# A change to a kernel

A Trainium2 kernel in Tile. Each change is traced through the code before it is run; then its result is given, and at the end why.

## The reference

~~~python
import math
import jax, jax.numpy as jnp
from jax import lax
import numpy as np
D_MODEL = 1024
BATCH = 1
SEQ = 256
DEPTH = 2
HEAD_DIM = 64
MEM_HEADS = 4
MEM_WIDTH = MEM_HEADS * HEAD_DIM
SB_HEADS = (D_MODEL - MEM_WIDTH) // (2 * HEAD_DIM)
MOBA_HEADS = SB_HEADS
SB_WIDTH = SB_HEADS * HEAD_DIM
MOBA_WIDTH = MOBA_HEADS * HEAD_DIM
MIX_WIDTH = SB_WIDTH + MOBA_WIDTH + MEM_WIDTH
IN_COLS = 4 * SB_WIDTH + 4 * MOBA_WIDTH + 2 * MEM_WIDTH
MEM_LEN = 256
SB_BLOCK = 128
MOBA_BLOCK = 256
MOBA_TOPK = 3
MOBA_Q_CHUNK = 64
ROPE_THETA = 500000.0
ROPE_DIMS = HEAD_DIM // 4
NORM_EPS = 1e-6
NEG_INF = -1e30
kernel_name = "hybrid_stickbreak_moba_memxattn"
def rms_norm(x, g):
    xf = x.astype(jnp.float32)
    y = xf * lax.rsqrt(jnp.mean(xf * xf, axis=-1, keepdims=True) + NORM_EPS)
    return (y * g.astype(jnp.float32)).astype(x.dtype)
def split_heads(t, n_heads):
    b, s, _ = t.shape
    return t.reshape(b, s, n_heads, HEAD_DIM).transpose(0, 2, 1, 3)
def merge_heads(t):
    b, h, s, d = t.shape
    return t.transpose(0, 2, 1, 3).reshape(b, s, h * d)
def partial_rotary(t, pos):
    half = ROPE_DIMS // 2
    inv_freq = jnp.float32(ROPE_THETA) ** (-jnp.arange(half, dtype=jnp.float32) * 2.0 / ROPE_DIMS)
    ang = pos.astype(jnp.float32)[:, None] * inv_freq[None, :]
    cos, sin = jnp.cos(ang), jnp.sin(ang)
    tf = t.astype(jnp.float32)
    x1, x2, rest = tf[..., :half], tf[..., half:ROPE_DIMS], tf[..., ROPE_DIMS:]
    out = jnp.concatenate([x1 * cos - x2 * sin, x2 * cos + x1 * sin, rest], axis=-1)
    return out.astype(t.dtype)
def stick_breaking_attention(q, k, v):
    T = q.shape[2]
    scale = HEAD_DIM ** -0.5
    outs = []
    for i in range(T // SB_BLOCK):
        q0, q1 = i * SB_BLOCK, (i + 1) * SB_BLOCK
        qb = q[:, :, q0:q1]
        kb, vb = k[:, :, :q1], v[:, :, :q1]
        z = jnp.einsum('bhqd,bhkd->bhqk', qb, kb, preferred_element_type=jnp.float32) * scale
        past = jnp.arange(q1)[None, :] < jnp.arange(q0, q1)[:, None]
        log_beta = jax.nn.log_sigmoid(z)
        log_one_minus = jnp.where(past, log_beta - z, 0.0)
        later = lax.cumsum(log_one_minus, axis=3, reverse=True) - log_one_minus
        w = jnp.where(past, jnp.exp(log_beta + later), 0.0)
        outs.append(jnp.einsum('bhqk,bhkd->bhqd', w.astype(v.dtype), vb))
    return jnp.concatenate(outs, axis=2)
def moba_attention(q, k, v):
    B, H, T, dh = q.shape
    n_blk = -(-T // MOBA_BLOCK)
    Tp = n_blk * MOBA_BLOCK
    pad = [(0, 0), (0, 0), (0, Tp - T), (0, 0)]
    kp, vp = jnp.pad(k, pad), jnp.pad(v, pad)
    kblk = kp.reshape(B, H, n_blk, MOBA_BLOCK, dh)
    vblk = vp.reshape(B, H, n_blk, MOBA_BLOCK, dh)
    kmean = jnp.mean(kblk.astype(jnp.float32), axis=3)
    topk = min(MOBA_TOPK, n_blk - 1)
    scale = dh ** -0.5
    bi = jnp.arange(B)[:, None, None, None]
    hi = jnp.arange(H)[None, :, None, None]
    def chunk(ci):
        c0 = ci * MOBA_Q_CHUNK
        qc = lax.dynamic_slice_in_dim(q, c0, MOBA_Q_CHUNK, axis=2)
        t_pos = c0 + jnp.arange(MOBA_Q_CHUNK)
        own = c0 // MOBA_BLOCK
        own_start = own * MOBA_BLOCK
        k_own = lax.dynamic_slice_in_dim(kp, own_start, MOBA_BLOCK, axis=2)
        v_own = lax.dynamic_slice_in_dim(vp, own_start, MOBA_BLOCK, axis=2)
        s_own = jnp.einsum('bhqd,bhkd->bhqk', qc, k_own, preferred_element_type=jnp.float32) * scale
        causal = (own_start + jnp.arange(MOBA_BLOCK))[None, :] <= t_pos[:, None]
        s_own = jnp.where(causal, s_own, NEG_INF)
        if topk > 0:
            gate = jnp.einsum('bhqd,bhnd->bhqn', qc.astype(jnp.float32), kmean)
            gate = jnp.where(jnp.arange(n_blk) < own, gate, -jnp.inf)
            _, sel = lax.top_k(gate, topk)
            sel_valid = sel < own
            k_sel = kblk[bi, hi, sel]
            v_sel = vblk[bi, hi, sel]
            s_sel = jnp.einsum('bhqd,bhqnkd->bhqnk', qc, k_sel, preferred_element_type=jnp.float32) * scale
            s_sel = jnp.where(sel_valid[..., None], s_sel, NEG_INF)
            s_sel = s_sel.reshape(B, H, MOBA_Q_CHUNK, topk * MOBA_BLOCK)
            p = jax.nn.softmax(jnp.concatenate([s_sel, s_own], axis=-1), axis=-1)
            p_sel = p[..., :topk * MOBA_BLOCK].reshape(B, H, MOBA_Q_CHUNK, topk, MOBA_BLOCK)
            p_own = p[..., topk * MOBA_BLOCK:]
            o = (jnp.einsum('bhqnk,bhqnkd->bhqd', p_sel.astype(v.dtype), v_sel)
                 + jnp.einsum('bhqk,bhkd->bhqd', p_own.astype(v.dtype), v_own))
        else:
            p_own = jax.nn.softmax(s_own, axis=-1)
            o = jnp.einsum('bhqk,bhkd->bhqd', p_own.astype(v.dtype), v_own)
        return o
    outs = lax.map(chunk, jnp.arange(T // MOBA_Q_CHUNK))
    return outs.transpose(1, 2, 0, 3, 4).reshape(B, H, T, dh)
def memory_attention(q, mk, mv):
    s = jnp.einsum('bhqd,bhmd->bhqm', q, mk, preferred_element_type=jnp.float32) * (HEAD_DIM ** -0.5)
    p = jax.nn.softmax(s, axis=-1)
    return jnp.einsum('bhqm,bhmd->bhqd', p.astype(mv.dtype), mv)
def setup_inputs(seed: int = 0) -> dict:
    key = jax.random.key(seed)
    ks = jax.random.split(key, 8)
    x = jax.random.normal(ks[0], (BATCH, SEQ, D_MODEL), jnp.float32)
    mem = jax.random.normal(ks[1], (BATCH, MEM_LEN, D_MODEL), jnp.float32)
    norm_g = 1.0 + 0.02 * jax.random.normal(ks[2], (DEPTH, D_MODEL), jnp.float32)
    w_in = jax.random.normal(ks[3], (DEPTH, D_MODEL, IN_COLS), jnp.float32) * D_MODEL ** -0.5
    mem_norm_g = 1.0 + 0.02 * jax.random.normal(ks[4], (DEPTH, D_MODEL), jnp.float32)
    w_mem_kv = jax.random.normal(ks[5], (DEPTH, D_MODEL, 2 * MEM_WIDTH), jnp.float32) * D_MODEL ** -0.5
    w_out = jax.random.normal(ks[6], (DEPTH, MIX_WIDTH, D_MODEL), jnp.float32) * MIX_WIDTH ** -0.5
    final_norm_g = 1.0 + 0.02 * jax.random.normal(ks[7], (D_MODEL,), jnp.float32)
    return {"x": x, "mem": mem, "norm_g": norm_g, "w_in": w_in, "mem_norm_g": mem_norm_g,
            "w_mem_kv": w_mem_kv, "w_out": w_out, "final_norm_g": final_norm_g}
def reference(x, mem, norm_g, w_in, mem_norm_g, w_mem_kv, w_out, final_norm_g):
    T = x.shape[1]
    pos = jnp.arange(T)
    widths = [SB_WIDTH] * 4 + [MOBA_WIDTH] * 4 + [MEM_WIDTH] * 2
    split_at = np.cumsum(widths)[:-1].tolist()
    for layer in range(DEPTH):
        h = rms_norm(x, norm_g[layer])
        proj = jnp.einsum('btd,dc->btc', h, w_in[layer])
        sb_q, sb_k, sb_v, sb_g, mb_q, mb_k, mb_v, mb_g, mem_q, mem_g = jnp.split(proj, split_at, axis=-1)
        o_sb = stick_breaking_attention(split_heads(sb_q, SB_HEADS), split_heads(sb_k, SB_HEADS),
                                        split_heads(sb_v, SB_HEADS))
        o_sb = merge_heads(o_sb) * jax.nn.silu(sb_g)
        q_mb = partial_rotary(split_heads(mb_q, MOBA_HEADS), pos)
        k_mb = partial_rotary(split_heads(mb_k, MOBA_HEADS), pos)
        o_mb = moba_attention(q_mb, k_mb, split_heads(mb_v, MOBA_HEADS))
        o_mb = merge_heads(o_mb) * jax.nn.silu(mb_g)
        m = rms_norm(mem, mem_norm_g[layer])
        mkv = jnp.einsum('bmd,dc->bmc', m, w_mem_kv[layer])
        mk, mv = jnp.split(mkv, 2, axis=-1)
        o_mem = memory_attention(split_heads(mem_q, MEM_HEADS), split_heads(mk, MEM_HEADS),
                                 split_heads(mv, MEM_HEADS))
        o_mem = merge_heads(o_mem) * jax.nn.silu(mem_g)
        mixed = jnp.concatenate([o_sb, o_mb, o_mem], axis=-1)
        x = x + jnp.einsum('btc,cd->btd', mixed, w_out[layer])
    return rms_norm(x, final_norm_g)
_drawn_inputs = setup_inputs
def setup_inputs(seed=0):
    import zlib
    import numpy as np
    out = dict(_drawn_inputs(seed))
    spreads = {}
    factors = {'norm_g': 5.072, 'mem_norm_g': 8.0, 'final_norm_g': 2.868}
    for name, (base, spread) in spreads.items():
        noise = np.random.default_rng([zlib.crc32(name.encode()), seed]).standard_normal(out[name].shape)
        drawn = base * np.exp(spread * noise) if base else spread * noise
        out[name] = __import__('jax').numpy.asarray(drawn.astype(out[name].dtype))
    for name, factor in factors.items():
        out[name] = (out[name] * factor).astype(out[name].dtype)
    return out
~~~

## The kernel

This version passes the check below. Parts that the changes do not touch are left out, as marked.

~~~python
from contextlib import ExitStack
import concourse.bass as bass
import concourse.tile as tile
from concourse import mybir
from concourse._compat import with_exitstack
F32 = mybir.dt.float32
FR = mybir.dt.float32r
BF = mybir.dt.bfloat16
AF = mybir.ActivationFunctionType
OP = mybir.AluOpType
AX = mybir.AxisListType
PSUM = bass.MemoryType.PSUM
DEPTH = 2
D = 1024
KT = 8
SBH = 6
MEMH = 4
EPS = 1e-6
CH = 768
COLS = {"sb_qk": (0, 768), "sb_q": (0, 384), "sb_k": (384, 384), "sb_v": (768, 384), "sb_g": (1152, 384),
        "mb_q": (1536, 384), "mb_k": (1920, 384), "mb_v": (2304, 384), "mb_g": (2688, 384),
        "mem_q": (3072, 256), "mem_g": (3328, 256)}
LEAD = 7
RAW = 6
KORD = ((0, 1, 2, 3, 4, 5, 6, 7), (0, 1, 2, 3, 4, 5, 6, 7))
LAT_SAME, LAT_CROSS = 130.0, 240.0
PE_LATE = 289.8
NORM_LATE = 2105.8
DG_LATE = 1032.3
COLD = 3900.0
PRI = {"sb": (54, 18), "mb": (0, 16), "mem": (38, 42)}
P_EV = 17
P_H0 = -8
P_RX = -8
P_M0 = 22
P_RM = 32
P_M1 = 40
URG = 2
X_AT = {5: 4, 6: 5, 7: 6, 8: 7}
CST_AT = 6
X0_AT = 9
X1_AT = 15
DMA_GBS = 330.0
SP_ISSUE = 450.0
POOL_ISSUE = 1000.0
POOL_TRIP = 5500.0
DMA_LAT = 2200.0
DMA_GBS_1K = 285.0
TRIP_LAT = 3500.0
MEM_AT = 1
ORDER = (["sb_qk", "mb_q", "mb_k", "mem_q", "mv", "sb_g", "mk", "mb_v", "sb_v", "mb_g", "mem_g"],
         ["mk", "mv", "mb_q", "mb_k", "sb_k", "sb_g", "mem_q", "sb_q", "sb_v", "mb_v", "mb_g", "mem_g"])
GATES = {"sb_g": ((0, 1), (2,)), "mb_g": ((0, 1), (2,)), "mem_g": ((0,), (1,))}
SCG = (((("sb", 0),), (("mb", 1),), (("sb", 1),), (("mem", 1), ("mb", 0), ("sb", 2)), (("mb", 2), ("mem", 0))),
       ((("sb", 1), ("sb", 0), ("mem", 1)), (("mb", 0), ("sb", 2)), (("mb", 2),), (("mb", 1), ("mem", 0))))
PVG = (((("mb", 0),), (("mem", 0), ("mem", 1)), (("sb", 0), ("mb", 2), ("mb", 1)), (("sb", 1), ("sb", 2))),
       ((("mb", 2), ("sb", 0)), (("mem", 1),), (("mem", 0), ("sb", 2), ("sb", 1), ("mb", 0), ("mb", 1))))
HOLD = 14778.1
HALVES = [("F", 1, "mb", 0), ("F", 1, "mem", 1), ("F", 1, "mem", 0)]
CROWD = 1
SPARE1 = 4
SPARE2 = 1
DVE_HI = 824.3
SLACK_PE = 51.6
SLACK = 104.0
def _free(ap):
    n = 1
    for d in ap.shape[1:]:
        n *= d
    return n
class Res:
    def __init__(self, items):
        self.items = [(0.0, None, i) for i in items]
    def best(self):
        return min(self.items, key=lambda r: r[0])
class Task:
    def __init__(self, gen, prio):
        self.gen, self.prio, self.eng, self.req = gen, prio, None, None
        self.t = self.t0 = 0.0
class Sched:
    def __init__(self):
        self.T = {"pe": 0.0, "act": 0.0, "dve": 0.0, "pool": 0.0, "sp": 0.0}
        self.tasks, self.ready, self.res = [], {}, {}
        self.form, self.held = "full", {}
        self.cur = None
    def spawn(self, gen, prio, t=0.0):
        k = Task(gen, prio)
        k.t = k.t0 = t
        self.tasks.append(k)
        self._step(k, None)
    def _step(self, k, val):
        prev, self.cur = self.cur, k
        try:
            k.req = k.gen.send(val)
        except StopIteration:
            self.tasks.remove(k)
        self.cur = prev
    def op(self, eng, cost):
        k = self.cur
        start = max(self.T[eng], k.t0)
        self.T[eng] = start + cost
        k.t, k.eng = start + cost, eng
    def mark(self, name):
        self.ready[name] = self.cur.t + LAT_CROSS
    def free(self, tag, buf):
        self.res[tag].items.append((self.cur.t + LAT_CROSS, None, buf))
    def _avail(self, k, eng):
# ... lines 108 to 113 left out
        for n in r.get("need", ()):
            if n not in self.ready:
                return None
            t = max(t, self.ready[n])
        for tag in r.get("alloc", ()):
            items = self.res[tag].items
# ... lines 120 to 124 left out
            if len(items) <= spare:
                return None
            t = max(t, self.res[tag].best()[0])
        cond = r.get("cond")
        if cond is not None and not cond():
            return None
        return t + r.get("late", PE_LATE) if eng == "pe" and k.gen.__name__ != "main" else t
    def _by_form(self, cands):
        def form(c):
            return c[3].req.get("form", "full")
# ... lines 135 to 150 left out
    def run(self):
        while self.tasks:
            cands = []
            for k in self.tasks:
                prio = k.prio() if callable(k.prio) else k.prio
                best = None
                for eng, cost in k.req["eng"]:
                    a = self._avail(k, eng)
                    if a is None:
                        continue
                    s = max(a, self.T[eng])
                    if best is None or s + cost < best[0]:
                        best = (s + cost, s, eng)
                if best:
# ... lines 165 to 169 left out
            if eng0 == "pe":
                cands = self._by_form(cands)
            _, _, eng, k = min(cands, key=lambda c: (c[1], c[0]))
            if eng == "pe":
                self.form = k.req.get("form", "full")
                self.held.pop(k, None)
            t = self._avail(k, eng)
            bufs = []
            for tag in k.req.get("alloc", ()):
                b = self.res[tag].best()
                self.res[tag].items.remove(b)
                bufs.append(b[2])
            k.t0 = t
            self._step(k, (eng, bufs))
@with_exitstack
def hybrid_trunk(ctx: ExitStack, tc: tile.TileContext, x, mem, norm_g, w_in, w_mem_kv, w_out,
                 final_norm_g, xT, memT, gcols, consts, out):
    nc = tc.nc
    cpool = ctx.enter_context(tc.tile_pool(name="const", bufs=1))
    ppool = ctx.enter_context(tc.tile_pool(name="psum", bufs=1, space=PSUM))
    ctx.enter_context(tc.manual_schedule())
    S = Sched()
    nc.scalar.preload_act_table_set("natural_log_exp_and_others")
    def is_psum(ap):
        return ap.tensor.name.startswith("bank")
    mode = {"m": None}
    def pe_mode(m, dt=None):
        full = (128, 128)
        if mode["m"] in (m, None):
            c = 0.0
        elif mode["m"] == full:
            c = 145.0 if m[0] == 128 else 196.0
        else:
            c = 110.0 if dt == BF else 205.0
        mode["m"] = m
        return c
    def mm(out, lhsT, rhs, start, stop, **kw):
        n = _free(rhs)
        half = lhsT.shape[0] == 64 or out.shape[0] == 64
        if lhsT.dtype == FR:
            c = max(111.0, n * 0.4167 + (20.0 if n > 384 else 13.0))
        elif lhsT.dtype == BF:
            c = max(28.0, n * 0.44)
        else:
            c = max(110.0, n * 1.667 + 10.0)
        nc.tensor.matmul(out, lhsT=lhsT, rhs=rhs, start=start, stop=stop, **kw)
        m = (lhsT.shape[0], out.shape[0])
        c = (0.5 * c if half else c) + pe_mode(m, lhsT.dtype)
        S.op("pe", c * (1.8 if S.T["pe"] < COLD else 1.0))
    def tr(out, in_, idt):
        nc.tensor.transpose(out, in_, idt)
        S.op("pe", 109.0 + pe_mode((128, 128)))
    def act(out, in_, func=AF.Copy, **kw):
        c = 0.833 * _free(in_) + (50.0 if is_psum(in_) else 93.0)
        for a in ("scale", "bias"):
            if a in kw and not isinstance(kw[a], float):
                c += 93.0
        if "accum_out" in kw:
            c += 93.0
        if func == AF.Copy and not kw:
            nc.scalar.copy(out, in_)
        else:
            nc.scalar.activation(out, in_, func, **kw)
        S.op("act", c)
    def tt(out, a, b, op):
        nc.vector.tensor_tensor(out, a, b, op=op)
        S.op("dve", 1.0417 * _free(out) + 69.0)
    def stt(out, a, s, b, op0, op1):
        nc.vector.scalar_tensor_tensor(out, a, s, b, op0=op0, op1=op1)
        S.op("dve", 1.0417 * _free(out) + (69.0 if isinstance(s, float) else 130.0))
    def ts(out, a, s, op=OP.mult):
        nc.vector.tensor_scalar(out, a, s, None, op0=op)
        S.op("dve", 1.0417 * _free(out) + 65.0)
    def copy(out, in_, eng):
        if eng == "act":
            act(out, in_)
        else:
            nc.vector.tensor_copy(out, in_)
            S.op("dve", _free(in_) * (1.0417 if is_psum(in_) else 0.52) + 65.0)
    def R(*eng, **kw):
        kw["eng"] = [e if isinstance(e, tuple) else (e, 0.0) for e in eng]
        return kw
    def sb(name, shape, dt=F32):
        return cpool.tile(shape, dt, name=name)
    xs = sb("xs", [128, 2, D])
    cst = sb("cst", [128, 512])
    gc = sb("gc", [128, 32])
    cmask = sb("cmask", [128, 256])
    neg = sb("neg", [128, 256], FR)
    negT, negone = neg[:, 0:128], neg[:, 128:256]
    junk = sb("junk", [128, 512], BF)
    gb = sb("gb", [128, D])
    uT = sb("uT", [128, KT, 256])
    Tb = [sb(f"T{i}", [128, KT, 512], FR) for i in range(2)]
    Ts = [(T[:, :, 0:256], T[:, :, 256:512], T) for T in Tb]
    mxhi = sb("mxhi", [128, KT, 256], FR)
    mxlo = sb("mxlo", [128, KT, 256], FR)
    qs = {n: sb(n + "_q", [128, c, 256]) for n, c in (("sb", 3), ("mem", 2))}
    ks = {n: sb(n + "_k", [128, c, 256]) for n, c in (("sb", 3), ("mem", 2))}
    qs["mb"], ks["mb"] = uT[:, 0:3, :], uT[:, 3:6, :]
    vv = {n: sb(n, [128, 2, h, d]) for n, h, d in (("sb_v", 6, 64), ("mb_v", 6, 64), ("mv", 4, 64))}
    gT = sb("gT", [128, KT, 256])
    S.res["ev"] = Res([sb(f"ev{i}", [128, 256]) for i in range(3)])
    raws = [sb(f"raw{i}", [128, CH]) for i in range(RAW)]
    both = [sb(f"hl{i}", [128, 2, CH], FR) for i in range(LEAD)]
    his, los = [b[:, 0, :] for b in both], [b[:, 1, :] for b in both]
    S.res["bank"] = Res([ppool.tile([128, 512], F32, name=f"bank{i}") for i in range(8)])
    S.res["a"] = Res([sb(f"a{i}", [128, 384]) for i in range(3)])
    S.res["w"] = Res([sb(f"w{i}", [128, 512]) for i in range(4)])
    S.res["ah"] = Res([(sb(f"ah{i}", [128, 384], FR), sb(f"al{i}", [128, 384], FR)) for i in range(2)])
    S.res["wT"] = Res([sb(f"wT{i}", [128, 384]) for i in range(4)])
    S.res["D"] = Res([sb(f"D{i}", [128, 1024]) for i in range(2)])
    S.res["F0"], S.res["F1"] = Res([]), Res([])
    dpool = ctx.enter_context(tc.tile_pool(name="turn", bufs=1, space=bass.MemoryType.DRAM))
    S.res["Z"] = Res([dpool.tile([128, 1024], F32, name=f"Z{i}") for i in range(3)])
    S.res["ga"] = Res([sb(f"ga{i}", [128, 768]) for i in range(2)])
    S.res["rn"] = Res([(sb(f"rn{i}", [128, 384]), sb(f"ru{i}", [128, 96])) for i in range(2)])
    S.res["st"] = Res([sb(f"st{i}", [128, 4]) for i in range(8)])
    rcx = sb("rcx", [128, 32])
    rcm = sb("rcm", [128, 32])
    rt = sb("rt", [128, 32])
    rbx = sb("rbx", [128, 256])
    rbm = sb("rbm", [128, 256])
    ss = {(l, t): sb(f"ss{l}{t}", [128, 8]) for l in range(DEPTH + 2) for t in range(2)}
    ident = cst[:, 0:128]
    cosr = cst[:, 128:320].rearrange("p (t h d) -> p t h d", t=2, h=6)
    nsin = cst[:, 320:416].rearrange("p (t h d) -> p t h d", t=2, h=6)
    psin = cst[:, 416:512].rearrange("p (t h d) -> p t h d", t=2, h=6)
    dma_t = {"t": 500.0}
    def queue(nbytes, run, now):
        dma_t["t"] = max(dma_t["t"], now) + nbytes / (380.0 if run >= 3072 else DMA_GBS if run > 1024 else DMA_GBS_1K)
        return dma_t["t"] + DMA_LAT
    def dma(dst, src, name=None, q=None, now=0.0):
        (q or nc.sync).dma_start(dst, src)
        if q is None:
            S.T["sp"] = max(S.T["sp"], now) + SP_ISSUE
        t = queue(_free(dst) * 4 * dst.shape[0], dst.shape[-1] * 4, now)
        if name:
            S.ready[name] = t
    class Piece:
        def __init__(self, name, layer, src, width):
            self.name, self.layer, self.width, self.src = name, layer, width, src
            self.nk = CH // width
            self.kord = KORD[layer] if name[:2] == "wo" else tuple(range(KT))
            self.kmap = {}
        def loc(self, k, col):
            c, j, o = [e for e in self.kmap[k] if e[0] <= col][-1]
            return j, o + col - c
# ... lines 318 to 361 left out
        for t, at in enumerate((X0_AT, X1_AT)):
# ... lines 363 to 367 left out
    def hi_task():
        for j, (p, kk, _, w) in enumerate(chunks):
            w = len(kk) * w
            e, _ = yield R(*([] if j in (0, 2) else [("act", 0.833 * w)]), ("dve", 0.52 * w + DVE_HI),
                           need=[("raw", j)] + ([("free", j - LEAD)] if j >= LEAD else []))
            copy(his[j % LEAD][:, :w], raws[j % RAW][:, :w], e)
            S.mark(("hi", j))
            prog["hi"] = j + 1
    def lo_task():
        for j, (p, kk, _, w) in enumerate(chunks):
            w = len(kk) * w
            yield R("dve", need=[("hi", j)])
            tt(los[j % LEAD][:, :w], raws[j % RAW][:, :w], his[j % LEAD][:, :w].bitcast(F32), OP.subtract)
            S.mark(("lo", j))
            prog["lo"] = j + 1
            dma_chunk(S.cur.t)
    def urgent(which):
        return lambda: -5 if prog[which] <= prog["cur"] + URG else 60
# ... lines 386 to 390 left out
    def load_xT(k0, k1, q=None, now=0.0):
        dma(uT[:, k0:k1, :], xT_r[:, k0:k1, :], ("xT", k0), q, now)
        for k in range(k0 + 1, k1):
            S.ready["xT", k] = S.ready["xT", k0]
# ... lines 395 to 406 left out
    def bcast_row(vec, name):
        nc.gpsimd.dma_start(gb, bass.AP(tensor=vec.tensor, offset=vec.offset, ap=[[0, 128], [1, D]]))
        S.ready[name] = queue(524288, 4096, S.cur.t + 2400.0) + 1000.0
    def setup():
        yield R("pool")
        nc.gpsimd.memset(rcx, 0.0)
        nc.gpsimd.memset(rcm, 0.0)
        nc.gpsimd.memset(negone.bitcast(F32), -1.0)
        nc.gpsimd.memset(cmask[:, 0:128], 0.0)
        S.op("pool", 2400.0)
        S.mark("setup0")
        yield R("pool", need=["cst", "msk"])
        m = S.res["w"].items[0][2][:, :256]
        nc.gpsimd.tensor_copy(cmask[:, 128:256], m[:, 128:256])
        nc.gpsimd.tensor_scalar(negT, m[:, 128:256], -1.0, -1.0, op0=OP.is_ge, op1=OP.mult)
        S.op("pool", 2400.0)
        S.mark("setup")
    def nat_k(p, X, t, acc, k, first, last):
# ... lines 425 to 439 left out
    def tr_k(p, X, c, acc, k):
        j, o = p.loc(k, c * 128)
        hi, lo = his[j % LEAD], los[j % LEAD]
        last = k == KT - 1
        if last:
            mm(acc[:, 256:512], lo[:, o:o + 128], X[0][:, k, :], False, False)
        mm(acc, hi[:, o:o + 128], X[2][:, k, :], k == 0, last)
        if not last:
            mm(acc[:, 256:512], lo[:, o:o + 128], X[0][:, k, :], False, False)
    def wneed(p, k, col=0):
        j = p.loc(k, col)[0]
        prog["cur"] = max(prog["cur"], j)
        return [("hi", j), ("lo", j)]
    def release(p, k):
        for _, j, _ in p.kmap[k]:
            if chunks[j][1][-1] == k:
                S.mark(("free", j))
    def nat_unit(p, X, t, acc, xneed, i0=0, i1=KT, seeded=False):
        for i in range(i0, i1):
            k = p.kord[i]
            yield R("pe", need=wneed(p, k) + xneed(k) + ["seeded"] * (seeded and i == 0))
            nat_k(p, X, t, acc, k, i == 0 and not seeded, i == KT - 1)
            if t == 1:
                release(p, k)
    def tr_unit(p, X, c, acc, xneed, last):
        for k in range(KT):
            yield R("pe", need=wneed(p, k, c * 128) + xneed(k))
            tr_k(p, X, c, acc, k)
            if last:
                release(p, k)
    def stat_block(src, sst, i, n):
        act(junk[:, :src.shape[-1]], src, AF.Square, scale=1.0 / 32, accum_out=sst[:, i:i + 1])
        if i < n - 1:
            yield R("dve")
            nc.vector.tensor_scalar(sst[:, 4 + i:5 + i], sst[:, i:i + 1], 1.0,
                                    sst[:, 3 + i:4 + i] if i else EPS, op0=OP.mult, op1=OP.add)
            S.op("dve", 75.0)
    def rstd(sst, n, r, need=()):
        yield R("act", need=need)
        act(r, sst[:, n - 1:n], AF.Ln, bias=sst[:, 2 + n:3 + n])
        yield R("act")
        act(r, r, AF.Exp, scale=-0.5)
    def row_stats(l, t, src, key, rc, rb):
        for i in range(2):
            yield R("act", need=[(key, t)])
# ... lines 485 to 495 left out
    def rows_done(key, name, rb):
        z = dpool.tile([1, 256], F32, name="rows_" + key)
        yield R("dve", need=["setup0", (key, "rows", 0), (key, "rows", 1)])
        nc.vector.transpose(rt, rcx if key == "x" else rcm)
        S.op("dve", 100.0)
        yield R("pool")
        for t in range(2):
            nc.gpsimd.dma_start(z[:, t * 128:t * 128 + 128].rearrange("o (i a) -> (o i) a", i=4), rt[t:128:32, :])
        S.op("pool", 2.0 * POOL_ISSUE)
        S.ready[name, "dump"] = S.cur.t + POOL_TRIP
        yield R("pool", need=[(name, "dump")])
        nc.gpsimd.dma_start(rb, z.broadcast_to([128, 256]))
        S.op("pool", POOL_ISSUE)
        queue(400000, 4096, S.cur.t)
        S.ready[name] = S.cur.t + POOL_TRIP + 1500.0
    def rows_task(l, src, key, name, rc, rb):
        for t in range(2):
            yield from row_stats(l, t, src(t), key, rc, rb)
        yield from rows_done(key, name, rb)
    def norm_task(l, t, H, done):
        src = xs[:, t, :]
        r = ss[l, t][:, 7:8]
        yield from rstd(ss[l, t], 3, r)
        for q in range(2):
            s = slice(q * 512, (q + 1) * 512)
            _, (w,) = yield R("dve", need=[("gb", 0)], alloc=["w"])
            stt(w, src[:, s], r, gb[:, s], OP.mult, OP.mult)
            _, (pt,) = yield R("pe", alloc=["bank"], late=NORM_LATE)
            for i in range(4):
# ... lines 525 to 531 left out
            yield R("dve")
            tt(o_lo, pv, o_hi.bitcast(F32), OP.subtract)
            S.free("bank", pt)
            S.mark(done + (q,))
        S.mark(done)
    def scale_hi(src, need, col, H, done):
        for k in range(KT):
            yield R("act", need=[need + (k,), "gc"])
            act(H[0][:, k, :], src[:, k, :], AF.Copy, scale=gc[:, col + k:col + k + 1])
            S.mark(done + ("hi", k))
    def scale_lo(src, need, col, H, done):
        for k in range(KT):
            yield R("dve", need=[done + ("hi", k)] + [("hi", 0)] * (k == 0))
            stt(H[1][:, k, :], src[:, k, :], gc[:, col + k:col + k + 1], H[0][:, k, :].bitcast(F32),
                OP.mult, OP.subtract)
            S.mark(done + (k,))
    def scale_task(src, need, col, H, done, prio):
        S.spawn(scale_hi(src, need, col, H, done), prio, S.cur.t)
        S.spawn(scale_lo(src, need, col, H, done), prio, S.cur.t)
    def load_memT(l):
        for q in range(4):
            dma(uT[:, q * 2:q * 2 + 2, :], memT_r[:, q * 2:q * 2 + 2, :], ("memT", l, 2 * q), now=S.cur.t)
            S.ready["memT", l, 2 * q + 1] = S.ready["memT", l, 2 * q]
    wTs, scs, sps, ws, Fs, ropes = {}, {}, {}, {}, {}, {}
    turn, place = {"sb": 0, "w": 0}, {}
    HCOL = {"sb": 0, "mb": 384, "mem": 768}
    QK = {"sb": ("sb_q", "sb_k"), "mem": ("mem_q", "mk"), "mb": ("mb_q", "mb_k")}
    begun = []
    VN = {"sb": "sb_v", "mb": "mb_v", "mem": "mv"}
    def move(out, src, scale=1.0):
        fast = 0.52 if not is_psum(src) else 1.04
        e, _ = yield R(("act", 0.833 * _free(src)), ("dve", fast * _free(src)))
        if e == "act":
            if isinstance(scale, float) and scale == 1.0:
                act(out, src)
            else:
                act(out, src, AF.Copy, scale=scale)
        elif isinstance(scale, float) and scale == 1.0:
            copy(out, src, "dve")
        else:
            ts(out, src, scale)
    def pair_scores(l, kind, c):
        group = [g for g in SCG[l] if (kind, c) in g][0]
        need = [(n, l, i) for k, i in group for n in QK[k]]
        _, sc = yield R("pe", need=["setup"] + need, alloc=["bank", "bank"],
                        spare=lambda: SPARE1 + 2 * (len(group) - 1) * (group not in begun),
                        spare2=SPARE2, form="row", crowd=CROWD if len(group) == 1 else 1)
        begun.append(group)
        if kind == "mem":
            regs = [(slice(0, 256), slice(0, 128), slice(0, 256)), (slice(256, 512), slice(128, 256), slice(0, 256))]
        elif kind == "sb":
            regs = [(slice(0, 256), slice(0, 128), slice(0, 256)), (slice(256, 384), slice(128, 256), slice(128, 256))]
        else:
            regs = [(slice(0, 128), slice(0, 128), slice(0, 128)), (slice(128, 384), slice(128, 256), slice(0, 256))]
        st, mv_ = (ks[kind], qs[kind]) if kind == "sb" else (qs[kind], ks[kind])
        for j, (o, a, b) in enumerate(regs):
            for h in range(2):
                r = slice(h * 64, h * 64 + 64)
                out, rhs = sc[h][:, o], mv_[r, c, b]
                if kind == "mb":
                    rhs = mv_.rearrange("p c x -> p (c x)").rearrange("p (i t c a) -> p c t i a", i=4, t=2, c=3)[r, c, 0:1 + j]
                    out = out.rearrange("p (t i a) -> p t i a", i=4, a=32)
                mm(out, st[r, c, a], rhs, j == 0, j == 1)
        if kind != "sb":
            place[l, kind, c] = len(place)
        for h in range(2):
            S.mark(("qkdone", l, kind, 2 * c + h))
            scs[l, kind, 2 * c + h] = sc[h]
    def sb_head(l, h):
        yield R("dve", need=[("qkdone", l, "sb", h)])
        zb = scs.pop((l, "sb", h))
        z = zb[:, :384]
        zd = zb.rearrange("p (j c) -> p j c", c=256)[:, :, 0:128]
        stt(zd, negT.bitcast(F32).unsqueeze(1).broadcast_to([128, 2, 128]), 1.0e30, zd, OP.mult, OP.add)
        _, (a,) = yield R("act", alloc=["a"])
        act(a, z, AF.Abs)
        yield R("act")
        act(a, a, AF.Exp, scale=-1.0)
        yield R("act")
        act(a, a, AF.Ln, bias=1.0)
        yield R("dve")
        stt(a, z, 0.0, a, OP.max, OP.add)
        e, (hl,) = yield R(("act", 320.0), ("dve", 200.0), alloc=["ah"], cond=lambda: 3 * l + h // 2 <= turn["sb"])
        copy(hl[0], a, e)
        yield R("dve")
        tt(hl[1], a, hl[0].bitcast(F32), OP.subtract)
        S.free("a", a)
        S.mark(("sp", l, h))
        sps[l, h] = (z, hl)
        yield R("act", need=[("sums", l, h // 2)])
        _, (wT,) = yield R("act", alloc=["wT"])
        act(wT[:, :384], z, AF.Exp)
        S.free("bank", zb)
        S.ready["wT", l, "sb", h] = S.cur.t + LAT_CROSS
        wTs[l, "sb", h] = wT
    def pair_sums(l, c):
        yield R("pe", need=[("sp", l, 2 * c), ("sp", l, 2 * c + 1)])
        zs = [sps.pop((l, 2 * c + b)) for b in range(2)]
        for z, hl in zs:
            for x in hl:
                mm(z[:, 0:384], negT, x, False, False, skip_group_check=True)
        for z, hl in zs:
            for i, x in enumerate(hl):
                mm(z[:, 128:256], negone, x[:, 256:384], False, i == 1, skip_group_check=True)
            S.free("ah", hl)
        turn["sb"] += 1
        S.mark(("sums", l, c))
    def soft_head(l, h, kind):
        mb = kind == "mb"
        reg = [(0, 128), (128, 384)] if mb else [(0, 256), (256, 512)]
        if mb:
            _, (st, w) = yield R("dve", alloc=["st", "w"], need=[("qkdone", l, kind, h)],
                                 cond=lambda: place[l, kind, h // 2] <= turn["w"] + 1)
            sc = scs.pop((l, kind, h))
            for t, (r0, r1) in enumerate(reg):
                nc.vector.tensor_tensor_reduce(w[:, r0:r1], sc[:, r0:r1], cmask[:, 256 - r1 + r0:256], -1.0, 3.0e38,
                                               OP.add, OP.min, st[:, t:t + 1])
                S.op("dve", 1.0417 * (r1 - r0) + 69.0)
                if t == 0:
                    yield R("dve")
            S.free("bank", sc)
            yield R("act")
            for t, (r0, r1) in enumerate(reg):
                act(w[:, r0:r1], w[:, r0:r1], AF.Exp, scale=-1.0, bias=st[:, t:t + 1], accum_out=st[:, 2 + t:3 + t])
        else:
            _, (st,) = yield R("dve", alloc=["st"], need=[("qkdone", l, kind, h)])
            sc = scs.pop((l, kind, h))
            for t, (r0, r1) in enumerate(reg):
                nc.vector.tensor_reduce(st[:, t:t + 1], sc[:, r0:r1], axis=AX.X, op=OP.max, negate=True)
                S.op("dve", 1.0417 * (r1 - r0) + 65.0)
                if t == 0:
                    yield R("dve")
            _, (w,) = yield R("act", alloc=["w"], cond=lambda: place[l, kind, h // 2] <= turn["w"] + 1)
            for t, (r0, r1) in enumerate(reg):
                act(w[:, r0:r1], sc[:, r0:r1], AF.Exp, bias=st[:, t:t + 1], accum_out=st[:, 2 + t:3 + t])
            S.free("bank", sc)
        yield R("dve")
        nc.vector.reciprocal(st[:, 0:2], st[:, 2:4])
        S.op("dve", 81.0)
        yield R("dve")
        for t, (r0, r1) in enumerate(reg):
            ts(w[:, r0:r1], w[:, r0:r1], st[:, t:t + 1])
        S.free("st", st)
        S.mark(("w", l, kind, h))
        ws[l, kind, h] = w
    def pair_turn(l, kind, c):
        n = 3 if kind == "mb" else 4
        e = 64 * n
        D = None
        for b in range(2):
            h = 2 * c + b
            _, bufs = yield R("dve", need=[("w", l, kind, h)], alloc=[] if b else ["D"])
            D = D or bufs[0]
            w = ws.pop((l, kind, h))
            o = D[:, :4 * e].rearrange("p (j m r) -> p m j r", j=4, r=32)[:, b * n:(b + 1) * n]
            nc.vector.transpose(o, w[:, :n * 128].rearrange("p (m j r) -> p m j r", j=4, r=32))
            S.op("dve", 1.0417 * n * 128 + 65.0)
            S.free("w", w)
        turn["w"] += 1
        F = yield from trip(D, None, e, ("F", l, kind, c), alloc=["F%d" % l])
        Fs[l, kind, c] = F
    def pair_task(l, kind, c):
        vn = VN[kind]
        V = vv[vn]
        k = HCOL[kind] // 128 + c
        group = [g for g in PVG[l] if (kind, c) in g][0]
        need = []
# ... lines 699 to 707 left out
        else:
            F = Fs.pop((l, kind, c))
# ... lines 710 to 729 left out
        _, (m,) = yield R("dve", need=[("g", l, k)], alloc=["ev"])
        tt(m, o[:, :256], gT[:, k, :], OP.mult)
        S.free("bank", o)
        S.mark(("gm", l, k))
        e, _ = yield R(("act", 306.0), ("dve", 200.0))
        copy(mxhi[:, k, :], m, e)
        yield R("dve")
        tt(mxlo[:, k, :], m, mxhi[:, k, :].bitcast(F32), OP.subtract)
        S.free("ev", m)
        S.mark(("mx", l, k))
    def gate_evac(l, kind, c, acc, group):
        k = HCOL[kind] // 128 + c
        need = [("gm", l - 1, k)] if l else ["rx"]
        yield R("act", need=[n for n in need if n != "rx"])
        act(gT[:, k, :], acc[:, 256:512])
        yield R("dve")
        tt(gT[:, k, :], acc[:, 0:256], gT[:, k, :], OP.add)
        S.free("bank", acc)
        if not l:
            yield R("dve", need=["rx"])
            tt(gT[:, k, :], gT[:, k, :], rbx, OP.mult)
        S.mark(("ge", l, k))
        if c == group[-1]:
            S.spawn(gate_task(l, HCOL[kind] // 128 + group[0], len(group)), 2, S.cur.t)
    def gate_task(l, k, n):
# ... lines 755 to 758 left out
        yield R("act")
        act(a, a, AF.Exp, scale=-1.0)
        yield R("act")
        act(a, a, AF.Ln, bias=1.0)
        yield R("dve")
        stt(a, g, 0.0, a, OP.min, OP.subtract)
        yield R("act")
        act(a, a, AF.Exp)
        yield R("dve")
        tt(g, g, a, OP.mult)
        S.free("ga", a0)
        for i in range(n):
            S.mark(("g", l, k + i))
    def rope_task(l, name, t, acc, scale):
        _, (rn,) = yield R("act", alloc=["rn"], need=["cst"] if l else ["cst", ("x", "rows", t)])
        n, u = rn
        act(n, acc[:, :384], AF.Copy, scale=scale)
        S.free("bank", acc)
        n3 = n.rearrange("p (h d) -> p h d", h=6)
        u3 = u.rearrange("p (h d) -> p h d", h=6)
        for o, a, b, op in ((u3[:, :, 0:8], n3[:, :, 8:16], nsin[:, t], OP.mult),
                            (u3[:, :, 8:16], n3[:, :, 0:8], psin[:, t], OP.mult),
                            (n3[:, :, 0:16], n3[:, :, 0:16], cosr[:, t], OP.mult),
                            (n3[:, :, 0:16], n3[:, :, 0:16], u3, OP.add)):
            yield R("dve")
            tt(o, a, b, op)
        ropes[l, name, t] = rn
        S.mark(("rope", l, name, t))
    def rope_turn(l, name):
        D = None
        for t in range(2):
            _, bufs = yield R("dve", need=[("rope", l, name, t)], alloc=[] if t else ["D"])
            D = D or bufs[0]
            rn = ropes.pop((l, name, t))
            o = D[:, :768].rearrange("p (j m r) -> p m j r", j=4, r=32)[:, t * 3:t * 3 + 3]
            nc.vector.transpose(o, rn[0].rearrange("p (m j r) -> p m j r", j=4, r=32))
            S.op("dve", 465.0)
            S.free("rn", rn)
        if name == "mb_k":
            yield from trip(D, ks["mb"].rearrange("p c x -> p (c x)"), 192, ("trip", l, name),
                            need=[("mT", l, k) for k in range(KT)])
        else:
            F = yield from trip(D, None, 192, ("trip", l, name), alloc=["ga"])
            e, _ = yield R(("dve", 464.0), ("act", 740.0), need=[("trip", l, name)] + [("mT", l, k) for k in range(KT)])
            copy(qs["mb"].rearrange("p c (t i a) -> p t c i a", t=2, i=4), F.rearrange("p (i t c a) -> p t c i a", i=4, t=2, c=3), e)
            S.free("ga", F)
            S.ready["trip", l, name] = S.cur.t + LAT_CROSS
        for c in range(3):
            S.ready[name, l, c] = S.ready["trip", l, name]
    def trip(D, F, e, name, need=(), alloc=()):
        _, (Z,) = yield R("sp", alloc=["Z"])
        Zv = Z[:, :4 * e]
        nc.sync.dma_start(Zv, D[:, :4 * e])
        S.op("sp", SP_ISSUE)
        t = queue(2048 * e, 4096, S.cur.t) + TRIP_LAT
        S.res["D"].items.append((t, None, D))
        S.ready[("dump",) + name] = t
        _, bufs = yield R("sp", need=[("dump",) + name] + list(need), alloc=alloc)
        F = bufs[0] if alloc else F
        Fv = F[:, :4 * e].rearrange("p (i e) -> p i e", i=4)
        for j in range(4):
            for i0 in range(0, 4, 2 if name in HALVES else 4):
                i1 = i0 + (2 if name in HALVES else 4)
                nc.sync.dma_start(Fv[32 * j:32 * j + 32, i0:i1],
                                  Zv.rearrange("(i r) (j e) -> j r i e", i=4, j=4)[j, :, i0:i1])
                S.op("sp", SP_ISSUE)
        t = queue(2048 * e, 1024, S.cur.t) + TRIP_LAT
        S.res["Z"].items.append((t, None, Z))
        S.ready[name] = t
        return F
    def evac_T(l, name, c, acc, scale, rb, rneed):
        kind = {"sb_q": "sb", "sb_k": "sb", "mem_q": "mem", "mk": "mem"}[name]
        need = [("qkdone", l - 1, kind, h) for h in (2 * c, 2 * c + 1)] if l else []
        dst = (qs if name in ("sb_q", "mem_q") else ks)[kind][:, c, :]
        sc = scale if rb is None else 1.0
        yield R("act", need=need)
        if sc == 1.0:
            act(dst, acc[:, 256:512])
        else:
            act(dst, acc[:, 256:512], AF.Copy, scale=sc)
        yield R("dve")
        stt(dst, acc[:, 0:256], sc, dst, OP.mult, OP.add)
        S.free("bank", acc)
        if rb is not None:
            yield R("dve", need=[rneed])
            stt(dst, dst, scale, rb, OP.mult, OP.mult)
        S.mark((name, l, c))
    def evac_v(l, name, t, acc, r, nh, rneed):
        kind = {"sb_v": "sb", "mb_v": "mb", "mv": "mem"}[name]
        need = [("pv", l - 1, kind, c) for c in range(nh // 2)] if l else []
        if name == "mv":
            dst = vv[name][:, t]
            yield R("act", need=need + [rneed])
            act(dst, acc[:, 256:512].rearrange("p (h d) -> p h d", h=nh), AF.Copy, scale=r)
            yield R("dve")
            stt(dst, acc[:, 0:256].rearrange("p (h d) -> p h d", h=nh), r, dst, OP.mult, OP.add)
            S.free("bank", acc)
            S.mark((name, l, "t", t))
            if (name, l, "t", 1 - t) in S.ready:
                S.mark((name, l))
            return
        yield R("act", "dve", need=need + ([rneed] if r is not None else []))
        yield from move(vv[name][:, t, :, 0:64], acc[:, :nh * 64].rearrange("p (h d) -> p h d", h=nh),
                        1.0 if r is None else r)
        S.free("bank", acc)
        S.mark((name, l, "t", t))
        if (name, l, "t", 1 - t) in S.ready:
            S.mark((name, l))
    def seed_task(acc):
        yield R("dve", need=[("res", 0, 2, 1)])
        copy(acc[:, :256], xs[:, 1, 768:1024], "dve")
        S.mark("seeded")
    def resid_task(l, i, t, acc, w, H):
        xb = xs[:, t, i * 384:i * 384 + w]
        if (l, i, t) == (1, 2, 1):
            xb = acc[:, :w]
        else:
            yield R("dve")
            tt(xb, acc[:, :w], xb, OP.add)
            S.free("bank", acc)
        yield R("act")
        yield from stat_block(xb, ss[l, t], i, 3)
        S.mark(("res", l, i, t))
        if l == 1:
            S.spawn(gain_task(i, t, w, xb), 0 if i == 2 else 70, S.cur.t)
        if i == 2 and l == 0:
            S.spawn(norm_task(l, t, H, ("h", 1, t)), 1, S.cur.t)
        elif i == 2:
            S.spawn(out_task(t), 0, S.cur.t)
    def gain_task(i, t, w, src):
        xb = slice(i * 384, i * 384 + w)
        yield R("dve", need=[("gb", 1)])
        tt(xs[:, t, xb], src, gb[:, xb], OP.mult)
        S.mark(("gain", i, t))
    def out_task(t):
        r = ss[1, t][:, 7:8]
        yield from rstd(ss[1, t], 3, r)
        for eng, a, b, q, blocks in (("act", 640, D, nc.scalar, (1, 2)), ("dve", 0, 256, nc.sync, (0,)),
                                     ("dve", 256, 640, nc.sync, (0, 1))):
            yield R(eng, need=[("gain", i, t) for i in blocks])
            s = xs[:, t, a:b]
            if eng == "act":
                act(s, s, AF.Copy, scale=r)
            else:
                ts(s, s, r)
            q.dma_start(out_r[:, t, a:b], s)
    def main():
        hT, mT = Ts
        yield R("dve")
        nc.vector.memset(junk, 0.0)
        S.op("dve", 150.0)
        _, (acc,) = yield R("pe", alloc=["bank"])
        for n in (512,) * 7 + (128,) * 7:
            mm(acc[:, :n], junk[:, :128], junk[:, :n], True, True)
        S.free("bank", acc)
        scale_task(uT, ("xT",), 0, hT, ("h", 0), P_H0)
# ... lines 915 to 917 left out
        def mem_loads():
            load_memT(0)
            dma(gb, mem_r[:, 0, :], ("mem", 0), now=S.cur.t)
            scale_task(uT, ("memT", 0), 16, mT, ("mT", 0), P_M0)
            S.spawn(rows_task(3, lambda t: gb, "mem", "rm", rcm, rbm), P_RM)
        late, given = [], set()
        def late_mem():
            yield R("sp", need=[("qkdone", 0, "mb", h) for h in range(6)])
            load_memT(1)
        S.spawn(late_mem(), 0)
        for l in range(DEPTH):
            rb = rbx if l == 0 else None
            if l == 0:
                def hneed(k):
                    return [("h", 0, k)]
            else:
                def hneed(k):
                    return [("h", 1, 0, k // 4), ("h", 1, 1, k // 4)]
            def mneed(k):
                return [("mT", l, k)]
            def bank():
                _, (acc,) = yield R("pe", alloc=["bank"], spare=0 if "rm" in S.ready else 1)
                return acc
            def T_piece(n, X, nchunk, need, post):
                p = pieces[n, l]
                for c in range(nchunk):
                    acc = yield from bank()
                    yield from tr_unit(p, X, c, acc, need, c == nchunk - 1)
                    S.spawn(post(c, acc), P_EV, S.cur.t)
            def N_piece(n, X, need, post):
                p = pieces[n, l]
                for t in range(2):
                    acc = yield from bank()
                    yield from nat_unit(p, X, t, acc if n == "mv" else acc[:, :p.width], need)
                    S.spawn(post(t, acc), P_EV, S.cur.t)
            def rr_(t, q=False):
                if l == 0:
                    return rcx[:, 2 * q + t:2 * q + t + 1]
                return None
# ... lines 957 to 967 left out
            if l == 0:
# ... lines 969 to 972 left out
                for k in range(KT):
                    if k < 4:
                        groups = [range(3), range(3, 6)] if k < 2 else [range(6)]
                        for g in groups:
# ... lines 977 to 982 left out
                            for w, h, need in steps:
                                prog["cur"] = max(prog["cur"], j)
                                yield R("pe", need=need)
                                for c in g:
                                    half = 256 if w is los or h == 1 else 0
                                    mm(accs[c][:, half:512 if h == 2 else half + 256],
                                       w[j % LEAD][:, o + c * 128:o + c * 128 + 128], hT[h][:, k, :], k == 0 and half == 0, False)
# ... lines 990 to 997 left out
            for i, p in enumerate(ORDER[l]):
# ... lines 999 to 1002 left out
                if p == "sb_q" and l == 1:
                    yield from T_piece(p, hT, 3, hneed, lambda c, acc: evac_T(l, "sb_q", c, acc, 0.125, rb, "rx"))
                elif p == "mk":
                    yield from T_piece("mk", mT, 2, mneed, lambda c, acc: evac_T(l, "mk", c, acc, 1.0, rbm, "rm"))
# ... lines 1007 to 1009 left out
                elif p == "sb_k":
                    yield from T_piece(p, hT, 3, hneed, lambda c, acc: evac_T(l, "sb_k", c, acc, 1.0, rb, "rx"))
                elif p in ("sb_v", "mb_v"):
                    yield from N_piece(p, hT, hneed, lambda t, acc: evac_v(l, p, t, acc, rr_(t), 6, ("x", "rows", t)))
                elif p == "mem_q":
                    yield from T_piece(p, hT, 2, hneed,
                                       lambda c, acc: evac_T(l, "mem_q", c, acc, 0.125, rb, "rx"))
                elif p == "mb_q":
                    S.spawn(rope_turn(l, p), 2, S.cur.t)
# ... lines 1019 to 1024 left out
                if {"mk", "mv"} <= set(ORDER[l][:i + 1]) and not S.res["F%d" % l].items and l not in given:
                    given.add(l)
                    for f in range(4):
                        S.free("F%d" % l, mT[2][:, 2 * f:2 * f + 2, :].rearrange("p k c -> p (k c)").bitcast(F32))
# ... lines 1029 to 1033 left out
            def xneed(k):
                return [("mx", l, k)]
            X = (mxhi, mxlo)
# ... lines 1037 to 1051 left out
            if l == 0:
                def late_gb():
                    yield R("pool", need=[("h", 1, 0), ("h", 1, 1)])
                    bcast_row(final_norm_g, ("gb", 1))
                    S.op("pool", 1040.0)
                S.spawn(late_gb(), 50)
            hT, mT = hN, mN
# ... lines 1059 to 1063 left out
_INS = ["x", "mem", "norm_g", "w_in", "w_mem_kv", "w_out", "final_norm_g"]
def _constants():
# ... lines 1066 to 1070 left out
    for t in range(2):
# ... lines 1072 to 1074 left out
        c[:, 128 + t * 96:128 + (t + 1) * 96] = np.tile(np.concatenate([cos, cos], 1), (1, 6))
        c[:, 320 + t * 48:320 + (t + 1) * 48] = np.tile(-sin, (1, 6))
        c[:, 416 + t * 48:416 + (t + 1) * 48] = np.tile(sin, (1, 6))
# ... lines 1078 to 1080 left out
def kernel(**inputs):
# ... lines 1082 to 1093 left out
    for name, a in arrays.items():
        args.append(nc.dram_tensor(name, a.shape, mybir.dt.from_np(a.dtype), kind="ExternalInput").ap())
    o = nc.dram_tensor("out_dram", (1, 256, 1024), F32, kind="ExternalOutput").ap()
# ... lines 1097 to 1101 left out
~~~

## The check

Each version is built for the chip and then run in the instruction-level simulator with its race detector on. The run must end, and the outputs must be finite and agree with the reference within bounds. A version can fail by a data race, a semaphore race, a deadlock, NaN or inf, wrong values, a read of memory that it has not written, or a refusal by the build. The simulator fills memory that was never written with NaN and refuses most reads of bytes that still belong to an earlier tile. Tile gives a tile its slot at its first write; tiles of one tag take their slots in the order in which the code first writes them, while other ready work may be reordered; a deadlock over slots is found when the kernel is built.

## Change 1, to the kernel above

~~~diff
--- before.py
+++ after.py
@@ -605,6 +605,7 @@
         stt(zd, negT.bitcast(F32).unsqueeze(1).broadcast_to([128, 2, 128]), 1.0e30, zd, OP.mult, OP.add)
         _, (a,) = yield R("act", alloc=["a"])
         act(a, z, AF.Abs)
+        nc.vector.tensor_tensor_scan(a, a, a, 0.0, OP.add, OP.max)
         yield R("act")
         act(a, a, AF.Exp, scale=-1.0)
         yield R("act")
~~~

### Trace

1. The diff has one hunk, in `sb_head`. After `act(a, z, AF.Abs)` it adds `nc.vector.tensor_tensor_scan(a, a, a, 0.0, OP.add, OP.max)`. It touches the SBUF tile `a` (tag "a", three buffers `a0`..`a2`, [128, 384] fp32) and adds a VectorE instruction. No PSUM bank, DRAM tile, shape or pool size changes. No `S.op` accompanies the line, so the cost model does not see it.

2. What `a` holds before the new line. `z = zb[:, :384]` holds scores with the mask added: `negT` times 1.0e30 is added to the two diagonal blocks through `zd`. `negT` is built by `tensor_scalar(negT, m, -1.0, -1.0, op0=OP.is_ge, op1=OP.mult)`, which gives -1 or 0, so masked entries of z become about -1e30. After `AF.Abs`, `a = |z|`: about 1e30 at masked places, and of ordinary score size elsewhere.

3. What the scan does. The operands are data0 = a, data1 = a, initial 0.0, op0 = add, op1 = max. The usual form of such a scan is state = (data0[i] op0 state) op1 data1[i], written out at each i along the free dimension. With a >= 0 and initial 0, state + a[i] >= a[i], so the max leaves the running sum. The output is the prefix sum of |z| along 384 columns. If the operators were combined in the other order, the result would be a running quantity too, not the identity in general.

4. First trips by hand for one partition: |z| = 0.5, 0.3, 0.8 gives 0.5, 0.8, 1.6. A middle trip, after 50 entries of mean about 0.8, gives about 40. Once a masked entry of 1e30 is met, the state stays at 1e30 or above. At most 256 masked entries sum to about 2.6e32, below the fp32 maximum near 3.4e38, so no inf arises.

5. Does the rest of the head absorb it? The next lines are `act(a, a, AF.Exp, scale=-1.0)`, `act(a, a, AF.Ln, bias=1.0)` and `stt(a, z, 0.0, a, OP.max, OP.add)`. The intended value is softplus(z) = max(z,0) + ln(1 + exp(-|z|)). With the prefix sum S in place of |z|, the second term becomes ln(1 + exp(-S)), which goes to 0 after a few columns. For z near 0 the term should be about 0.69; with S = 40 it is 0. So softplus loses up to 0.69 per entry, typically around 0.4.

6. Does the loss reach the output? `hl` is split from `a`, and `pair_sums` accumulates `mm(z[:, 0:384], negT, x, ...)` and `negone` over the keys, so z becomes log weight = z minus the sum of softplus over later keys. Layout: for "sb", `st, mv_ = ks, qs`, so keys are on partitions and queries on columns; the scan runs over queries. A query with 100 later keys should have a large subtraction; missing about 0.4 per key leaves exp(z) too large by a factor e^40 in places. The weights are consumed unnormalised: `act(wT, z, AF.Exp)` feeds the value product. The own-softplus term is in the sum too, so weights can exceed 1 with no bound other than what max(z,0) subtracts.

7. Could the error overflow into inf? max(z,0) is still subtracted in full, so each term removed is at least max(z,0), and the exponent is at most z - max(z,0) minus nonnegative terms, hence at most 0. Weights stay at or below 1. The step 6 factor is relative to tiny true weights; values stay finite. For a query, remote keys now receive weights that should be smaller, an order-one error in the heads, later amplified through the residual and layer 2.

8. Is the instruction legal? In and out are fp32 in SBUF, the same tile, same start partition, so the quadrant rule on two SBUF inputs holds. The Trainium skill names `tensor_tensor_scan` among VectorE instructions. In-place: each element is read before its own place is written, with equal addresses; the overlap hazard on that page belongs to 2-port modes, single-source.

9. Is it ordered? Act writes `a`, the scan reads and writes it, Act reads it again. Tile tracks these accesses and emits semaphores, and a manual schedule fixes issue order: the scan precedes the Exp in program order, so neither a race nor a cycle follows. `S.cur` timing does not differ in the model.

10. Weighing: the scan is ordered, legal and finite, and it replaces |z| with a running sum on every stick-breaking head of both layers. The forecast is finite outputs that differ from the reference far beyond bounds.

Verdict before the run: it gives wrong values (chance of passing: 4 in 100).

### Result

The version gave wrong values.

~~~text
output 0 (1, 256, 1024): relative error 2.230e-01 (under 2e-2 is asked for); farthest at (0, 212, 610): -0.8297122120857239 for -7.000585556030273
~~~

## Why change 1 failed

Another version passed the same check. Against the failing version:

~~~diff
--- before.py
+++ after.py
@@ -237,6 +237,9 @@
     def stt(out, a, s, b, op0, op1):
         nc.vector.scalar_tensor_tensor(out, a, s, b, op0=op0, op1=op1)
         S.op("dve", 1.0417 * _free(out) + (69.0 if isinstance(s, float) else 130.0))
+    def ptt(out, a, b, op):
+        nc.gpsimd.tensor_tensor(out, a, b, op=op)
+        S.op("pool", 4.5 * _free(out) + 150.0)
     def ts(out, a, s, op=OP.mult):
         nc.vector.tensor_scalar(out, a, s, None, op0=op)
         S.op("dve", 1.0417 * _free(out) + 65.0)
@@ -605,7 +608,6 @@
         stt(zd, negT.bitcast(F32).unsqueeze(1).broadcast_to([128, 2, 128]), 1.0e30, zd, OP.mult, OP.add)
         _, (a,) = yield R("act", alloc=["a"])
         act(a, z, AF.Abs)
-        nc.vector.tensor_tensor_scan(a, a, a, 0.0, OP.add, OP.max)
         yield R("act")
         act(a, a, AF.Exp, scale=-1.0)
         yield R("act")
@@ -831,7 +833,7 @@
         kind = {"sb_q": "sb", "sb_k": "sb", "mem_q": "mem", "mk": "mem"}[name]
         need = [("qkdone", l - 1, kind, h) for h in (2 * c, 2 * c + 1)] if l else []
         dst = (qs if name in ("sb_q", "mem_q") else ks)[kind][:, c, :]
-        sc = scale if rb is None else 1.0
+        sc = scale
         yield R("act", need=need)
         if sc == 1.0:
             act(dst, acc[:, 256:512])
@@ -841,8 +843,8 @@
         stt(dst, acc[:, 0:256], sc, dst, OP.mult, OP.add)
         S.free("bank", acc)
         if rb is not None:
-            yield R("dve", need=[rneed])
-            stt(dst, dst, scale, rb, OP.mult, OP.mult)
+            yield R("pool", need=[rneed])
+            ptt(dst, dst, rb, OP.mult)
         S.mark((name, l, c))
     def evac_v(l, name, t, acc, r, nh, rneed):
         kind = {"sb_v": "sb", "mb_v": "mb", "mv": "mem"}[name]
~~~

The fault is the added line `nc.vector.tensor_tensor_scan(a, a, a, 0.0, OP.add, OP.max)`. It overwrites |z| with a running result along the columns, before `act(a, a, AF.Exp, scale=-1.0)` and `act(a, a, AF.Ln, bias=1.0)`.

For "sb", `st, mv_ = (ks[kind], qs[kind])`, so keys lie on partitions and queries on columns. The reference's mask is strict (`<`), so query 0 has no past key. Column 0 of `z` is therefore about -1e30 on every partition, and |z| there is about 1e30. All entries of `a` are non-negative, so a scan by add and max, in either order, stays at about 1e30 or above from column 0 on. Exp gives 0 and Ln(1 + 0) gives 0 everywhere. After `stt(a, z, 0.0, a, OP.max, OP.add)`, `a` is only max(z, 0) and lacks ln(1 + exp(-|z|)), up to 0.69 per entry.

`pair_sums` then subtracts too little for the key itself and for the later keys, and exp(z) weights keys too heavily. The values stay finite, as the message shows. The kernel before the change passes and differs by this line alone, so this line is what puts the error at 2.230e-01.

The repair deletes the scan and so cures the fault. The rule is the reference's softplus, from the code. A chip would compute the same wrong formula (not run).

The trace in hindsight. The forecast was right. Steps 3 and 5 decided it: the scan replaces |z| and the log term dies.

Step 4 is false in "gives 0.5, 0.8, 1.6" as first trips, and in "Once a masked entry of 1e30 is met" after some 50 entries: column 0 is masked on every partition, so the state is about 1e30 from the start. Step 5 is false in "after a few columns": the term is 0 from the first column. Its "typically around 0.4", step 4's "mean about 0.8" and step 6's e^40 are far off too: `norm_g` is scaled by 5.072, so entries of q and k are near 5, z has a spread near 26, and the mean loss is nearer 0.03 per key. Step 6 is also false in "weights can exceed 1": the own key's max(z,0) is subtracted in full, so the exponent is at most 0, as step 7 says.

The 2.6e32 bound holds (256 times 1e30). Step 3's operator order is an assumption, but either order gives the same loss. The finite result settles step 7's question about inf.

To carry over. When a scan is inserted in place on an operand that already carries mask values, find the first column that holds a mask value, then follow what the next nonlinear function makes of the running result.
